# A change to a kernel

A Trainium2 kernel in Tile. Each change is traced through the code before it is run; then its result is given, and at the end why.

## The inputs

From the reference program:

~~~python
D_MODEL = 2048
BATCH = 1
SEQ = 512
DEPTH = 1
MEM_LEN = 256
ROPE_THETA = 500000.0
EPS = 1e-6
Q_BLOCK = 128
NEG = -1e30
NSA_HEADS = 16
NSA_KV_HEADS = 4
NSA_HPG = NSA_HEADS // NSA_KV_HEADS
NSA_DK = 96
NSA_DV = 64
NSA_ROT = NSA_DK // 4
CMP_BLOCK = 32
CMP_STRIDE = 16
SEL_BLOCK = 64
SEL_TOPK = 16
WINDOW = 512
MLA_HEADS = 16
MLA_NOPE = 64
MLA_ROPE = 32
MLA_DV = 64
MLA_Q_RANK = 512
MLA_KV_RANK = 256
XA_HEADS = 4
XA_DIM = 128
D_FF = 4 * D_MODEL
SPLITS = (NSA_HEADS * NSA_DK,
          NSA_KV_HEADS * NSA_DK, NSA_KV_HEADS * NSA_DV,
          NSA_KV_HEADS * NSA_DK, NSA_KV_HEADS * NSA_DV,
          NSA_KV_HEADS * NSA_DK, NSA_KV_HEADS * NSA_DV,
          NSA_HEADS * 3,
          MLA_Q_RANK, MLA_KV_RANK, MLA_ROPE,
          D_MODEL, D_MODEL)
D_IN = (NSA_HEADS * NSA_DK + 3 * NSA_KV_HEADS * (NSA_DK + NSA_DV) + NSA_HEADS * 3
        + MLA_Q_RANK + MLA_KV_RANK + MLA_ROPE + 2 * D_MODEL)
kernel_name = 'hybrid_nsa_mla_gated_block'
~~~

The reference program's inputs, by name, type and shape:

~~~text
x: float32 [1, 512, 2048]
mem: float32 [1, 256, 2048]
g_mix: float32 [1, 2048]
w_in: float32 [1, 2048, 8400]
cmp_pos_k: float32 [1, 32, 96]
cmp_w1_k: float32 [1, 3072, 96]
cmp_w2_k: float32 [1, 96, 96]
cmp_pos_v: float32 [1, 32, 64]
cmp_w1_v: float32 [1, 2048, 64]
cmp_w2_v: float32 [1, 64, 64]
mla_g_q: float32 [1, 512]
mla_w_uq: float32 [1, 512, 1536]
mla_g_kv: float32 [1, 256]
mla_w_uk: float32 [1, 256, 1024]
mla_w_uv: float32 [1, 256, 1024]
w_o_nsa: float32 [1, 1024, 2048]
w_o_mla: float32 [1, 1024, 2048]
w_out: float32 [1, 2048, 2048]
g_xattn: float32 [1, 2048]
g_mem: float32 [1, 2048]
xa_wq: float32 [1, 2048, 512]
xa_wkv: float32 [1, 2048, 1024]
xa_wo: float32 [1, 512, 2048]
g_mlp: float32 [1, 2048]
w_ff1: float32 [1, 2048, 8192]
w_ff2: float32 [1, 8192, 2048]
g_final: float32 [2048]
~~~

## The kernel

This version passes the check below. Parts that the changes do not touch are left out, as marked.

~~~python
from collections import deque
from contextlib import ExitStack
import numpy as np
import concourse.bass as bass
import concourse.tile as tile
from concourse import mybir
F32 = mybir.dt.float32
F32R = mybir.dt.float32r
AF = mybir.ActivationFunctionType
OP = mybir.AluOpType
S, D, DFF, MEM = 512, 2048, 8192, 256
KT = D // 128
# ... lines 13 to 19 left out
N_SLOTS, N_PAIRS, PAIR = 40, 5, 2112
O_KC, O_VC, O_KS, O_VS, O_KW, O_VW, O_G, O_CQ, O_GA, O_GB = (
    1536, 1920, 2176, 2560, 2816, 3200, 3456, 3504, 4304, 6352)
LAG, LEAD = 2, 0.22
# ... lines 24 to 30 stand in the diff
    (("q", 0), ("q", 1), ("q", 2), ("vc", 2), ("vc", 3), ("g", 0)),
    (("ks", 0), ("kw", 0), ("q", 3), ("q", 4), ("vs", 0), ("vw", 0)),
    (("ks", 1), ("kw", 1), ("q", 5), ("q", 6), ("vs", 1), ("vw", 1)),
    (("q", 7), ("q", 8), ("q", 9), ("q", 10), ("q", 11)),
    (("ks", 2), ("kw", 2), ("q", 12), ("q", 13), ("vs", 2), ("vw", 2)),
    (("ks", 3), ("kw", 3), ("q", 14), ("q", 15), ("vs", 3), ("vw", 3)))
# ... lines 37 to 60 left out
G_MIX, G_XA, G_MEM, G_MLP, G_Q, G_KV, G_N = 0, 16, 32, 48, 64, 68, 70
M_PK, M_PV, M_W2K, M_W2V, M_N = 0, 32, 64, 160, 224
O_PART = {"q": 0, "kc": O_KC, "vc": O_VC, "ks": O_KS, "vs": O_VS, "kw": O_KW, "vw": O_VW, "g": O_G}
def part_cols(nm):
    return 48 if nm == "g" else 64 if nm[0] == "v" else 96
def _col(v):
    return np.ascontiguousarray(v.reshape(-1, 128).T)
def _units(a):
    u = {}
    w = a["w_in"][0].reshape(KT, 128, -1)
# ... lines 71 to 151 left out
class Slots:
# ... lines 153 to 155 left out
        self.free, self.of, self.low = deque(range(n)), {}, n
        self.lent, self.out = deque(), {}
        self.puts, self.since = 0, deque([0] * n)
        self.newer = False
    def get(self):
        return self.take(max(0, len(self.free) - KEEP) if self.newer else 0)
# ... lines 162 to 168 left out
    def add(self, pool, n):
        m = self.size
        self.more, self.size = pool, m + n
        self.free.extend(range(m, m + n))
        self.since.extend([self.puts] * n)
    def plain(self):
        if not self.lent or len(self.free) > KEEP and self.since[0] < self.lent[0][1]:
            return self.take(0)
        t = self.lent.popleft()[0]
        self.out[id(t)] = t
        return t
    def put(self, t):
        self.puts += 1
        if id(t) in self.out:
            self.lent.append((self.out.pop(id(t)), self.puts))
        else:
            self.free.append(self.of.pop(id(t))[0])
            self.since.append(self.puts)
    def lend(self, *areas):
        self.puts += 1
        self.lent.extend((t, self.puts) for t in areas)
BLOCKS = ((0, 0), (0, 1), (1, 1), (1, 1), (0, 1), (1, 0), (1, 0))
def dram(tag):
    if tag[0] != "wo":
        return tag
    _, n, c, i = tag
    return "wo", c, *BLOCKS[n], i
class Stream:
    RAW, HLB, LOOK = 2, 3, 4
    def __init__(self, k, dram_w, order, info, first_load=False):
        self.k, self.dram, self.order, self.info = k, dram_w, order, info
# ... lines 200 to 203 left out
        self.late = deque()
        self.log = []
        self.last = len([t for t in order if t[0] not in ("gt", "f1", "f2")]) if order else 0
        self.at, self.user, self.sums = {}, {}, {}
# ... lines 208 to 227 left out
    def done(self, t):
# ... lines 229 to 289 left out
    def trim(self):
        self._low(0)
        i = (self.n - 1) % self.HLB
        for t in [*self.raw, *(t for j, h in enumerate(self.hl) if j != i for t in h)]:
            self.k.slots.put(t)
        self.raw, self.hl = [], [self.hl[i]]
# ... lines 296 to 299 left out
    def get(self, tag):
        n = self.n
        self.n += 1
        if self.order is None:
            self.log.append(tag)
            return HL(*self.hl[0])
        assert self.order[n] == tag, (self.order[n], tag)
        self._split(2 * (n + self.HLB) - 1)
        while self.nl < 2 * n + 2:
            self._low(len(self.late) - 1)
        c = self.info[dram(tag)][1]
        h, l = self.hl[n % self.HLB]
        return HL(h[:, :c], l[:, :c])
# ... lines 313 to 316 left out
def drain(g):
    for _ in g:
        pass
class Side:
# ... lines 321 to 323 left out
        self.post = None
        self.pace = 1.0
        self.acc = self.pacc = 0.0
    def add(self, g):
        self.q.append(g)
    def step(self):
# ... lines 330 to 337 left out
    def end_post(self):
        while self.post is not None:
            self.starved = False
            self.step_post()
            if self.starved and not self.step():
                raise RuntimeError("no area is free")
    def run(self, n, post):
        self.k.tick()
        if post and self.post is not None:
            self.pacc += self.pace
# ... lines 348 to 351 left out
        while self.acc >= 1:
            self.acc -= 1
            if not self.step():
                self.acc = 0
    def drain(self):
        self.end_post()
        while self.step():
            pass
        self.k.settle()
        self.acc = 0
class Layer:
    def __init__(self, tc, ctx, a, order, info):
# ... lines 364 to 379 left out
        self.d_nsa = dr.tile([8, 128, 512], F32, name="d_nsa")
# ... lines 381 to 385 left out
        self.slots = Slots(sp, "s", N_SLOTS, 1024)
        self.pairs = Slots(sp, "d", N_PAIRS - 2, PAIR)
# ... lines 388 to 390 left out
        self.W = Stream(self, a["wts"], self.parts[0], info, True)
        self.bg = None
        cp = self.cp
        self.gains = cp.tile([128, G_N], F32, name="gains")
# ... lines 395 to 400 left out
        self.PP = cp.tile([128, 2560], F32, name="PP")
        self.P = [self.PP[:, 1280 * i:1280 * i + 1280] for i in range(2)]
        self.pi = self.pti = 0
# ... lines 404 to 409 stand in the diff
        t.matmul(ps, a.hr, b.lr, start=False, stop=False)
        t.matmul(ps, a.lr, b.hr, start=False, stop=last)
    def mm_x(self, ps, a, b, first, last):
        t = self.nc.tensor
        t.matmul(ps, a.hr, b.hr, start=first, stop=False)
        t.matmul(ps, a.lr, b.hr, start=False, stop=False)
        t.matmul(ps, a.hr, b.lr, start=False, stop=last)
    def split(self, o, src, scale=None):
        nc = self.nc
        if scale is None:
            nc.scalar.copy(o.hr, src)
            nc.vector.tensor_sub(o.lr, src, o.hi)
        else:
            nc.scalar.activation(o.hr, src, AF.Copy, scale=scale)
            nc.vector.scalar_tensor_tensor(o.lr, src, scale, o.hi, op0=OP.mult, op1=OP.subtract)
# ... lines 425 to 428 left out
    def later(self, kind, runs, f):
        self.lows.append([self.n_mm if kind == "mm" else self.n_st, runs, f, kind])
    def split_late(self, o, src, scale=None, runs=0, kind="st"):
        nc = self.nc
        if scale is None:
            nc.scalar.copy(o.hr, src)
            low = lambda: nc.vector.tensor_sub(o.lr, src, o.hi)
        else:
            nc.scalar.activation(o.hr, src, AF.Copy, scale=scale)
            low = lambda: nc.vector.scalar_tensor_tensor(o.lr, src, scale, o.hi, op0=OP.mult, op1=OP.subtract)
# ... lines 439 to 441 left out
        for _, _, f, _ in now:
# ... lines 443 to 447 left out
    def new_st(self):
        self.n_st += 1
        self.settle(lambda e: e[3] == "st" and e[0] <= self.n_st - 3)
        return self.psst.tile([128, 512], F32, name="st")
# ... lines 452 to 454 left out
    def slot_hl(self, rows=128, n=512):
        t = self.slots.get()
        h = HL(t[:rows, :n], t[:rows, 512:512 + n])
        h.slot = t
        return h
    def put(self, *hs):
        for h in hs:
            t = h.slot if isinstance(h, HL) else h
            (self.pairs if id(t) in self.pairs.of else self.slots).put(t)
    def halves(self, n):
        sl = [self.slots.get() for _ in range((n + 1) // 2)]
        return [sl[i // 2][:, (i % 2) * 512:(i % 2) * 512 + 512] for i in range(n)], sl
# ... lines 467 to 481 left out
        ps = self.new_st()
# ... lines 483 to 487 left out
        ps = self.new_st()
# ... lines 489 to 492 left out
    def sumsq(self, src, k, sq, acc):
        nc = self.nc
        if k == 0:
            nc.scalar.activation(acc, src, AF.Square)
        else:
            nc.scalar.activation(sq, src, AF.Square)
            nc.gpsimd.tensor_add(acc, acc, sq)
# ... lines 500 to 513 left out
    def heads_T(self, n, take):
        for v in range(n):
            while not self.slots.free:
                self.side.starved = True
                yield
            ps = self.new_st()
            for tt in range(4):
                self.nc.tensor.transpose(ps[:96, tt * 128:tt * 128 + 128], self.Rv(tt, 512)[:, v * 96:v * 96 + 96],
                                         self.ident)
            h = self.slot_hl(96)
            self.split_late(h, ps[:96, :], runs=2)
            take(h)
            yield
        self.settle()
    def chunk(self, name, c, ncols, evac, rate, nk=16, per=2, xs=None, on_k=None):
        xs = xs or self.X
        ps = [self.new_mm()[:, :ncols] for _ in range(4)]
# ... lines 531 to 550 left out
    def ft(self, name, f, xs, rate=0.0, n=512, on_k=None, turn=0):
        ps = self.new_mm()[:, :n]
# ... lines 553 to 570 left out
    def scores(self, item):
# ... lines 572 to 593 left out
        def step(i):
# ... lines 595 to 634 left out
    def values(self, item):
# ... lines 636 to 639 left out
        n_groups, st = len(groups), {}
# ... lines 641 to 660 left out
        def pv(n):
            if item["first"] and n == 0:
                self.O = self.new_o()
            for kt in groups[n]:
                first = item["first"] and n == 0 and kt == groups[n][0]
                last = item["last"] and n == n_groups - 1 and kt == groups[n][-1]
                h, a = st[kt]
                v, o = item["v"](kt), self.O[:, a:512]
                if mem:
                    self.mm(o, v, h, first, last)
                    continue
# ... lines 672 to 676 left out
        def step(n):
# ... lines 678 to 681 left out
        return [lambda n=n: step(n) for n in range(n_groups + LAG)]
    def attend(self, items, start=None):
        if start:
            start()
        for it in items:
            a = self.scores(it)
            b = self.values(self.prev) if self.prev else []
            done = self.prev and self.prev.get("done")
            self.prev = it
            for f in merge(a, b, LEAD):
                self.settle(lambda e: e[1] <= 0 or e[3] == "x")
                f()
                yield
            if it.get("read"):
                it["read"]()
            if done:
                done()
    def flush(self):
        for f in self.values(self.prev):
            self.settle(lambda e: e[1] <= 0 or e[3] == "x")
            f()
            yield
        if self.prev.get("done"):
            self.prev["done"]()
        self.prev = None
    def out_pair(self, h, dram):
        def fin(O):
            nc = self.nc
            p = slice(64 * (h % 2), 64 * (h % 2) + 64)
            s = self.ost[:, :]
            nc.scalar.copy(s[p, :], O[0:64, :])
            def rest():
# ... lines 714 to 719 stand in the diff
        nc, a = self.nc, self.a
        self.X = [self.slot_hl() for _ in range(KT)]
        self.xraw, self.xslots = self.halves(8)
# ... lines 723 to 725 left out
        self.W.prime(0)
        nc.scalar.dma_start(self.gains, a["gains"])
# ... lines 728 to 730 left out
        nc.scalar.activation(first, first, AF.Copy, scale=first[:, 0:1])
        self.xload(1)
        self.W.prime(1)
# ... lines 734 to 742 left out
        z, ps = z.bitcast(F32R), self.new_st()
        for _ in range(8):
            self.nc.tensor.matmul(ps, z[:, :128], z, start=True, stop=True)
        self.put(t)
    def new_acc(self):
        s = self.acc_slot = self.slots.get()
        self.acc, self.macc = s[:, :512], s[:, 512:768]
# ... lines 750 to 752 left out
    def xload(self, upto):
        while self.xd <= upto and self.xd < KT:
            self.nc.sync.dma_start(self.xraw[self.xd % 6], self.a["xT"][self.xd])
            self.xd += 1
    def xsplit(self, k):
        self.split(self.X[k], self.xraw[k % 6], self.gains[:, G_MIX + k:G_MIX + k + 1])
    def x0split(self, o):
        self.split(self.X[0][:, o], self.x0[:, 1:513][:, o], self.x0[:, :1])
    def xprep(self, k):
        for j in (1,) if k == 0 else (2,) if k == 1 else (3, 4) if k == 2 else (k + 2,):
            if j < KT:
                self.xsplit(j)
        self.sumsq(self.xraw[k % 6] if k else self.x0[:, 1:513], k, self.xraw[6 + k % 2], self.acc)
# ... lines 766 to 768 left out
    def proj(self):
        nc = self.nc
        kh, kl, self.vc2 = self.KC[:, :PAIR], self.KC[:, PAIR:], self.pairs.get()
# ... lines 772 to 794 left out
        for c, parts in enumerate(CHUNKS):
# ... lines 796 to 801 left out
            self.chunk("P", c, n, evac, 0 if c < 2 else T["r0"] if c == 2 else T["r1"],
                       on_k=on_k0 if c == 0 else on_k1 if c == 1 else None)
# ... lines 804 to 810 left out
    def proj_post(self, c):
# ... lines 812 to 818 left out
        if g is not None:
# ... lines 820 to 822 left out
            kp, vs = self.pairs.get(), self.slots.get()
# ... lines 824 to 862 left out
        if c in READY:
            h0, h1 = READY[c]
            g = h0 // 4
            def start():
# ... lines 867 to 870 left out
                ks, c = self.grp[g][1], self.kcc[:, g * 32:g * 32 + 32]
# ... lines 872 to 887 left out
        ps = self.new_st()
# ... lines 889 to 897 left out
    def compress(self):
# ... lines 899 to 913 left out
        def fetch():
            if not pieces:
                return
            nm, d, p0 = pieces.popleft()
            n = 8 * d
            w1, rw = a["w1" + nm][:, p0 * d:p0 * d + n], self.slots.get()
            nc.sync.dma_start(rw[:d, :n], w1)
            if nm == "v":
                nc.sync.dma_start(rw[64:, :n], w1)
            raws.append((nm, d, p0, rw))
        def split():
            if not raws:
                return
            nm, d, p0, rw = raws.popleft()
            n = 8 * d
            wh = self.slots.get()
            if nm == "k":
                wl = self.slots.get()
                w = HL(wh[:, :n], wl[:, :n])
                nc.scalar.copy(w.hr[:d], rw[:d, :n])
                nc.vector.tensor_sub(w.lr[:d], rw[:d, :n], w.hi[:d])
                ready.append((p0, w, [wh, wl]))
            else:
                w = wh.rearrange("p (t e) -> p t e", t=8)
                r3, wr = rw[:, :n].rearrange("p (t e) -> p t e", t=8), w.bitcast(F32R)
                nc.scalar.copy(wr[:, :, :64], r3)
                nc.vector.tensor_sub(wr[:, :, 64:], r3, w[:, :, :64])
                ready.append((p0, wr, [wh]))
            self.put(rw)
        fetch()
        fetch()
        for _ in range(3):
# ... lines 946 to 949 left out
        for nm, d, w2c in (("k", 96, M_W2K), ("v", 64, M_W2V)):
# ... lines 951 to 989 left out
            yield
        self.put(hs)
    def cmp_taps(self, nm, p0, w, acc):
# ... lines 993 to 995 left out
        for i in range(8):
            late, q = divmod(p0 + i, 16)
            run = slice(132 * q + 6 * late, 132 * q + 6 * late + 126)
            o = slice(2 * late, 2 * late + 126)
            first = p0 + i == 0
            if nm == "k":
# ... lines 1002 to 1005 left out
                yield
            else:
                mm(acc[:, o], w[:, i, :], self.vc2.bitcast(F32R)[:, run], first)
                if i % 2:
                    yield
    def nsa_items(self, g, heads):
        kp, ks, kw, vs, _ = self.grp[g]
        vr, vcr = vs.bitcast(F32R), self.vcc.bitcast(F32R)
        its = []
        for h in heads:
            gate = [lambda i, c=3 * h + b: self.G[:, i, c:c + 1] for b in range(3)]
            q, last = self.q[h], h % 4 == 3
            its.append({"q": q, "k": ks, "gate": gate[1], "cgate": self.G[:, :, 3 * h], "first": True, "last": False,
                        "both": self.grp[g][4],
                        "v": lambda kt: vcr[:, g, :] if kt == 4 else vr[:, kt * 128:kt * 128 + 128]})
            its.append({"q": q, "k": kw, "gate": gate[2], "first": False, "last": True,
                        "fin": self.out_pair(h, self.d_nsa),
# ... lines 1023 to 1025 left out
            if last:
                its[-1]["done"] = lambda: self.put(vs, *([self.nsa_slot] if g == 3 else []))
        return its
    def proj_m(self, rate):
# ... lines 1030 to 1032 left out
        self.cq, self.ckv, self.cpairs = [], [], []
        def evac(c):
            def f(tt, ps):
                nc.scalar.activation(self.Rv(tt, NC_M[c]), ps, AF.Copy, scale=self.rx[:, tt:tt + 1])
            return f
        def post(c):
            for tt in range(4):
                r = self.Rv(tt, 512)
                sq = self.gst
                n = 384 if c == 0 else 128
                nc.scalar.activation(sq[:, :n], r[:, :n], AF.Square, accum_out=self.ssq[:, 4 * c + tt:4 * c + tt + 1])
                if c:
                    nc.scalar.activation(sq[:, 128:384], r[:, 128:384], AF.Square, accum_out=self.ssk[:, tt:tt + 1])
                    self.rope(r[:, 384:416].rearrange("p (n d) -> p n d", n=1), 1, 0, ROT_B, C_CB, C_SB, tt)
                    nc.gpsimd.tensor_copy(r[:, 416:448], r[:, 384:416])
                yield
            for j in range(3):
                ps = self.new_st()
                for tt in range(4):
# ... lines 1052 to 1060 stand in the diff
                yield
            self.settle()
            if c:
                nc.vector.tensor_add(self.ssq[:, :4], self.ssq[:, :4], self.ssq[:, 4:8])
                nc.vector.tensor_scalar(self.ssq[:, 4:8], self.ssk, 2.0, None, op0=OP.mult)
        ml = self.mem_load()
# ... lines 1067 to 1075 stand in the diff
        self.put(self.X[-1])
        drain(ml)
    def mla_q(self, q, rate):
        nc = self.nc
        out = []
        def evac(tt, ps):
            nc.scalar.activation(self.Rv(tt, 384), ps, AF.Copy, scale=self.rq[:, tt:tt + 1])
        def post():
            for tt in range(4):
                self.rope(self.Rv(tt, 384).rearrange("p (n d) -> p n d", n=4), 4, DV, ROT_B, C_CB, C_SB, tt)
                yield
            yield from self.heads_T(4, out.append)
# ... lines 1088 to 1094 stand in the diff
        vv = vs[:, :2048].rearrange("p (h k d) -> p h k d", h=4, k=4)
        def evac(tt, ps):
            sc = self.rkv[:, tt:tt + 1]
            r = self.Rv(tt, 384).rearrange("p (n d) -> p n d", n=4)
            p = ps.rearrange("p (w n d) -> p w n d", w=2, n=4)
            nc.scalar.activation(r[:, :, :64], p[:, 0], AF.Copy, scale=sc)
            nc.gpsimd.tensor_copy(r[:, :, 64:], self.Rv(tt, 512)[:, None, 416:448].to_broadcast([128, 4, 32]))
            hi, lo = vv[:, :, tt, :64], vv[:, :, tt, 64:]
# ... lines 1103 to 1110 stand in the diff
        for j in range(4):
            its.append({"q": qs[j], "k": ks[j], "first": True, "last": True,
                        "fin": self.out_pair(4 * q + j, self.d_mla),
                        "v": lambda kt, o=512 * j: vr[:, o + kt * 128:o + kt * 128 + 128],
                        "read": lambda j=j: self.put(qs[j], ks[j])})
        its[-1]["done"] = lambda: self.put(vs)
        return its
    def wn(self, c, rate, on_k=None):
        nc = self.nc
        st, sl = self.halves(4)
        def evac(tt, ps):
            nc.scalar.copy(st[tt], ps)
            nc.scalar.dma_start(self.d_n[tt][:, 512 * c:512 * c + 512], st[tt])
# ... lines 1124 to 1191 stand in the diff
        for tt in range(4):
            self.nc.sync.dma_start(self.gl[c][tt].rearrange("p (s n) -> p s n", s=2),
                                   self.d_g[tt].rearrange("p (s n) -> p s n", s=2)[:, :, 512 * c:512 * c + 512])
    def mixed(self, c):
        g = self.gl.pop(c)
        for f in range(4):
# ... lines 1198 to 1201 left out
            yield
        self.put(*g)
    def mix(self):
        v = self.nc.vector
        self.rp = [self.pairs.get() for _ in range(4)]
        self.RES = [self.rp[d // 4][:, d % 4 * 512:d % 4 * 512 + 512] for d in range(KT)]
        self.S, self.rows = {}, []
        self.gated(0)
        for c in range(4):
            if c < 3:
                self.gated(c + 1)
            def evac(tt, ps, g=self.gl[c]):
                x = g[tt][:, 512:]
                v.scalar_tensor_tensor(x, x, 1.0, ps, op0=OP.add, op1=OP.mult)
                v.tensor_add(g[tt][:, :512], g[tt][:, :512], x)
            def on_k(k):
                if c > 1 and k == 7:
                    self.s_low(0, c - 2)
                elif c > 1 and k == 6:
                    self.s_high(0, c - 2)
                if c > 1 and k % 2:
                    t = self.slots.get()
                    d = 2 * len(self.rows)
                    self.rows.append(t)
                    for e in range(2):
                        self.nc.sync.dma_start(t[:, 512 * e:512 * e + 512], self.a["xT"][d + e])
            self.chunk("wm", c, 512, evac, 0, nk=8, xs=self.M, on_k=on_k)
            self.side.post = self.mixed(c)
# ... lines 1230 to 1232 left out
    def s_sum(self, n, i):
# ... lines 1234 to 1236 left out
        if n == 1 and i == 0:
            self.mp = self.pairs.get()
# ... lines 1239 to 1241 left out
        elif n == 2:
            v.tensor_sub(m, m, self.part(0, 0, i))
        elif n == 3:
            v.tensor_add(m, m, self.part(0, 1, i))
        elif n == 4:
# ... lines 1247 to 1260 left out
    def w_out(self):
        nc, v = self.nc, self.nc.vector
        banks = [[self.new_mm() for _ in range(4)], None]
        self.acc, sq = self.PP[:, 2048:], [self.PP[:, 512 * i:512 * i + 512] for i in range(2)]
# ... lines 1265 to 1268 left out
        def home(d):
# ... lines 1270 to 1273 left out
            if at == len(self.hp):
                self.hp.append(self.pairs.get())
            return area(self.hp[at], d % 2), None
        def finish():
            d = ready.popleft()
# ... lines 1279 to 1281 left out
            self.split(h, res[d], self.gains[:, G_XA + d:G_XA + d + 1])
            self.sumsq(res[d], len(self.HG) - 1, sq[d % 2], self.acc)
        for n in range(7):
# ... lines 1285 to 1289 left out
            elif n == 6:
                self.put(self.rp[2], self.rp[3])
            for c in range(4):
                ps = banks[which][c]
                for i in range(2):
                    w = self.W.get(("wo", n, c, i))
                    S = self.S.get((n, i))
                    for kk in range(4):
# ... lines 1298 to 1301 left out
                        if kk == 1:
                            self.W.mid()
                            if n == 0 and c == 1:
                                for _ in range(2):
                                    self.side.step_post()
                                if i:
                                    self.side.end_post()
# ... lines 1309 to 1323 left out
        while ready:
# ... lines 1325 to 1327 left out
    def mm7(self, ps, a, b, first, last):
        m = self.nc.tensor.matmul
        m(ps, a.hr, b.hr, start=first, stop=False, skip_group_check=True)
        m(ps, a.hr, b.lr, start=False, stop=False, skip_group_check=True)
# ... lines 1332 to 1355 stand in the diff
        nc = self.nc
        def on1(k):
            if k == 0:
                ps = self.new_st()
                for t in range(2):
                    nc.tensor.matmul(ps[:, t:t + 1], self.macc[:, t * 128:t * 128 + 128], self.ones,
                                     start=True, stop=True)
                nc.vector.tensor_scalar(self.ssq[:, 8:], ps[:, :2], 0.25, None, op0=OP.mult)
        ps = self.ft("mk", h, self.MX, rate, n=256, on_k=on1 if h == 1 else None)
        self.later("mm", 1, lambda: nc.scalar.copy(self.kf[:, h * 256:h * 256 + 256], ps))
    def mem_v(self, rate):
        nc = self.nc
        ps = [self.new_mm() for _ in range(2)]
        for u in range(8):
            w = self.W.get(("mv", u, 0))
            for kk in range(2):
                k = 2 * u + kk
                for i in range(2):
                    self.mm(ps[i], self.MX[k][:, i * 128:i * 128 + 128], w[:, kk * 512:kk * 512 + 512], k == 0, k == 15)
                    self.side.run(rate, i == 1)
                if kk == 0:
                    self.W.mid()
        for i in range(2):
            nc.scalar.copy(self.vf[:, i * 512:i * 512 + 512], ps[i])
    def mem_scale(self):
        nc = self.nc
        t = self.slots.get()
        rbm = t[:, :256]
        self.bcast(self.rm, rbm, 2)
        k = self.kf.rearrange("p (h m) -> p h m", h=4)
        nc.vector.tensor_mul(k, k, rbm[:, None, :].to_broadcast([128, 4, 256]))
        for i in range(2):
            v = self.vf[:, i * 512:i * 512 + 512]
            nc.scalar.activation(v, v, AF.Copy, scale=self.rm[:, i:i + 1])
        self.put(t)
    def cross(self, rate):
        nc = self.nc
        self.pt = [self.slot_hl() for _ in range(LAG + 1)]
        tmp, sl = self.halves(2)
        self.oX = [self.slot_hl() for _ in range(4)]
        ks, vs = ((self.slots.get(), self.slots.get()) for _ in range(2))
        K, V = HL(*ks), HL(*vs)
        raw, qs = [], []
        def query(h):
            t = tmp[h % 2]
            nc.vector.tensor_mul(t, raw[h], self.rbc)
            q = self.slot_hl()
            self.split(q, t)
            qs.append(q)
        def attention(h):
            q = qs[h]
            self.side.add(self.attend([{
                "mem": True, "q": q, "k": K[:, h * 256:h * 256 + 256], "first": True, "last": True,
                "v": lambda kt: V[:, kt * 512 + h * 128:kt * 512 + h * 128 + 128],
                "fin": lambda O: self.split_late(self.oX[h], O, runs=1, kind="o"), "done": lambda: self.put(q)}]))
        def on_k(h, k):
            if h == 0 and k == 0:
                self.split(K, self.kf)
                self.split(V, self.vf)
            elif h == 0 and k == 15:
                self.rx2 = self.col_stats(self.acc, "rx2")
            elif h == 1 and k == 5:
                self.bcast(self.rx2, self.rbc)
                query(0)
            elif h == 1 and k == 9 or h > 1 and k == 4:
                attention(h - 1)
# ... lines 1422 to 1426 left out
        for _ in range(N_PAIRS):
# ... lines 1428 to 1432 left out
        for f in range(4):
            ps = [self.new_mm() for _ in range(4)]
            for h in range(2):
                w = self.W.get(("xo", f, h))
                for kk in range(2):
                    k = 2 * h + kk
                    if f == 0 and k == 3:
                        self.side.drain()
# ... lines 1441 to 1469 left out
    def res_use(self, d, mlp):
        for t in range(2):
            self.nc.scalar.activation(mlp.x(d, t), self.RES[d][:, 256 * t:256 * t + 256], AF.Copy,
                                      scale=self.gains[:, G_MLP + d:G_MLP + d + 1])
class Mlp:
# ... lines 1475 to 1479 left out
    NP = 7 * CH
    N = 8 * NP
# ... lines 1482 to 1486 left out
        k.slots.newer = True
        self.k, self.nc, self.W = k, k.nc, k.W
        self.raw, self.hl, self.chain, self.third = {}, {}, {}, {}
        self.S, self.sums, self.m = {}, {}, None
# ... lines 1491 to 1495 left out
        self.A = {(t, h): [k.slots.plain() for _ in range(2)] for t in range(2) for h in range(2)}
    def x(self, d, t):
        return self.A[t, d // 8][d // 4 % 2][:, d % 4 * 256:d % 4 * 256 + 256]
# ... lines 1499 to 1502 left out
    def load(self, i):
# ... lines 1504 to 1506 left out
        src = self.W.src(tag) if self.W.order is not None else None
        if n in (0, 3, 5):
            t = self.k.slots.plain()
# ... lines 1510 to 1512 left out
            elif n == 3:
                self.third[j] = t
        else:
            t = (self.third if n == 4 else self.chain)[j]
            self.nc.gpsimd.dma_start(t, src, accum_op=OP.add)
# ... lines 1518 to 1527 left out
    def loads(self, upto):
        while self.nl < upto:
            self.load(self.nl)
            self.nl += 1
    def prep(self, i):
        n = self.N
        self.loads(min(i + 2, n))
        while self.nh < min(i + 2, n):
            self.high(self.nh)
            self.nh += 1
        while self.no < min(i + 1, n):
            self.low(self.no)
            self.no += 1
        self.loads(min(i + 2 + LOADS, n))
    def block(self, c, a):
        if c < self.CH:
            t = self.k.slots.plain()
            self.A[a] = [t]
            self.nc.sync.dma_start(t, self.k.d_u[c, a[1], a[0]].rearrange("p k n -> p (k n)"))
    def blocks(self, p):
# ... lines 1548 to 1550 left out
        elif c >= 0:
# ... lines 1552 to 1555 left out
    def add(self, n, h, o):
        v, A = self.adder(), self.A
        if n == 1:
            v.tensor_sub(o, A[1, 0][h], A[1, 1][h])
        elif n == 2:
            v.tensor_sub(o, self.m[h], A[0, 0][h])
        elif n == 3:
# ... lines 1563 to 1579 stand in the diff
                self.m = [self.k.slots.plain()]
            t = self.m[0]
            self.add(n, 0, t)
        x = HL(self.k.slots.get(), self.k.slots.get())
        self.nc.scalar.copy(x.hr, t)
        self.S[p, h] = (x, t)
    def stat_low(self, p, h):
        x, t = self.S[p, h]
        self.nc.vector.tensor_sub(x.lr, t, x.hi)
        n, put = self.kind(p), self.k.put
        if p >= self.NP:
            if n == 4:
                put(*self.m, *self.A[0, 0], *self.A[1, 0])
            elif n >= 5:
                put(t)
        else:
            if p == 4:
                put(self.A[1, 0][h])
            if p >= self.NP - 7:
                put(t)
    def ahead(self, step):
        if step < 2:
            self.stat(0, step)
            self.prep(step - 1)
        else:
            self.stat_low(0, step - 2)
            self.prep(step - 1)
    def run(self, out):
        k = self.k
        if self.W.order is None:
            self.W.log += [("f1", c, h, b, i) for c in range(8) for h in range(2) for b in range(2) for i in range(4)]
            self.W.log += [("f2", t, h) for t in range(DFF // 128) for h in range(2)]
        for t in range(4):
            self.jobs.append((3 + 3 * t, lambda t=t: self.res_T(3, t)))
# ... lines 1614 to 1618 left out
        for p in range(last):
# ... lines 1620 to 1633 left out
            for j in range(4):
                i = 4 * p + j
                while self.jobs and (self.jobs[0][0] <= i or i == 4 * self.NP + 3):
                    self.jobs.popleft()[1]()
# ... lines 1638 to 1685 left out
        m(ps, a.hr, b.hr, start=first, stop=False, skip_group_check=True)
        m(ps, a.hr, b.lr, start=False, stop=False, skip_group_check=True)
        m(ps, a.lr, b.hr, start=False, stop=last, skip_group_check=True)
# ... lines 1689 to 1691 left out
        _, blk, sign = self.USE[n]
# ... lines 1693 to 1715 left out
    def use2(self, p, ps, ts=range(2)):
        n = self.kind(p)
        _, (a, b), sign = self.USE[n]
# ... lines 1719 to 1740 left out
        ps, u = self.bank() if q == 3 else k.new_st() if t % 2 else k.new_o(), self.half()
# ... lines 1742 to 1750 left out
        ps, u = self.bank(), self.us[self.nu % 6]
# ... lines 1752 to 1773 left out
    def end(self, p, X, r):
# ... lines 1775 to 1793 left out
        r2 = self.rstd([2], between=lambda: v.tensor_add(self.row(3, 0), X[2], self.row(3, 0)))
# ... lines 1795 to 1797 left out
        for e, ps in enumerate((X[3][:, :256], y[:, :256])):
# ... lines 1799 to 1816 left out
        self.times(2, r2, 640, 1024)
        nc.sync.dma_start(self.out[2][:, 640:1024], self.R[2, 0][:, 640:])
        h, q, t, r = (self.cols[:, i:i + 1] for i in range(22, 26))
        nc.scalar.activation(q, cs[1], AF.Sqrt, scale=1.0 / D, bias=c)
        v.scalar_tensor_tensor(h, cs[1], -0.5 / D, ch, op0=OP.mult, op1=OP.add)
        v.reciprocal(q, q)
        v.scalar_tensor_tensor(t, q, h, q, op0=OP.mult, op1=OP.mult)
        v.scalar_tensor_tensor(r, t, 1.5, q, op0=OP.add, op1=OP.mult)
        ends = ((0, 256), (256, 1024))
        for i, (a, b) in enumerate(((0, 128), (128, 512), (512, 1024))):
            self.times(3, r, a, b)
            nc.sync.dma_start(self.out[3][:, a:b], self.R[3, 0][:, a:b])
            if i < 2:
                a, b = ends[i]
                x = self.R[3, 1][:, a:b]
                nc.scalar.activation(x, x, AF.Copy, scale=r)
# ... lines 1833 to 1839 left out
    def rstd(self, ts, name=None, between=None):
# ... lines 1841 to 1843 left out
        nc.vector.tensor_reduce(s, self.cols[:, 4 * ts[0]:4 * ts[0] + 4 * n].rearrange("p (t q) -> p t q", q=4),
                                axis=mybir.AxisListType.X, op=OP.add)
# ... lines 1846 to 1848 left out
    def scaled(self, t, b, r, queue):
        x, nc = self.R[t, b], self.nc
        nc.scalar.activation(x, x, AF.Copy, scale=r)
# ... lines 1852 to 1859 left out
class Gates(Mlp):
    CH = 4
    NP = 7 * CH
    N = 4 * NP
# ... lines 1864 to 1866 left out
    def __init__(self, k):
        k.slots.newer = True
        self.k, self.nc, self.W = k, k.nc, k.W
        self.raw, self.hl, self.chain, self.third = {}, {}, {}, {}
        self.S, self.sums, self.m, self.C = {}, {}, None, {}
# ... lines 1872 to 1874 left out
    def adder(self):
        return self.nc.gpsimd
    def tag(self, p, h, b, j):
# ... lines 1878 to 1919 stand in the diff
        for t in k.lent:
            k.pairs.put(t)
    def part(self, p, j, ps, ts):
# ... lines 1923 to 1925 left out
        for t in range(2):
            for i in range(2):
                o = (2 * j + i) % 4 * 256 + 128 * t
                self.mm(ps[t], S[:, o:o + 128], B[:, 512 * i:512 * i + 512], first and i == 0, last and i == 1)
                if self.tail:
                    k.side.run(self.rate, False)
# ... lines 1932 to 1941 stand in the diff
        if j % 2:
            k.put(S.hi, S.lo)
    def rows(self, dram, blk, c):
        a, b = blk
        o = 1024 * c + 512 * b
        return dram[2 * a:2 * a + 2, :, o:o + 512].rearrange("t p n -> p t n")
    def before(self, c, n):
        if c < 2 and n > 2:
# ... lines 1950 to 1956 stand in the diff
            C[blk] = self.k.slots.plain()
        for t in range(2):
            o = C[blk][:, 512 * t:512 * t + 512]
            if n < 3:
                nc.scalar.copy(o, ps[t])
                continue
            if n == 3:
                nc.vector.tensor_sub(o, ps[t], o)
            elif n == 4:
                nc.vector.tensor_sub(o, o, ps[t])
            elif n == 5:
                nc.vector.tensor_add(o, ps[t], o)
            tt = 2 * blk[0] + t
            nc.scalar.activation(o, ps[t] if n == 6 else o, AF.Tanh, scale=self.half_rx[:, tt:tt + 1])
        if n < 3:
            return
        o = C.pop(blk)
        if c < 2:
# ... lines 1975 to 1981 stand in the diff
        k.gl = {}
        m = k.load_o(k.d_mla, k.M)
        for _ in m:
            yield
        W = Stream(k, k.a["wts"], k.parts[1], k.info)
        W.log = k.W.log
        k.W = W
        k.W.prime(2)
        yield
        k.W.mid()
        yield
        k.W.mid()
        yield
def _emit(tc, ctx, a, order, info):
# ... lines 1996 to 1998 left out
    L.proj_m(T["r2"])
    L.side.pace = 1.0
    g = L.mla()
    L.W.end()
    g.run(T["rt"])
# ... lines 2004 to 2007 left out
def _host(inputs):
    a = {k: np.asarray(v) for k, v in inputs.items()}
    u = _units(a)
    L = _emit(_Null(), _Null(), {k: _Null() for k in ("xT", "x0", "memT", "gains", "cst", "sml", "w1k", "w1v", "wts", "gfin", "out")},
              None, None)
    order = L.W.log
    kept = list(dict.fromkeys(dram(t) for t in order))
    assert len(set(order)) == len(order) and len(kept) == len(u)
# ... lines 2016 to 2024 left out
    sml[:96, M_PK:M_PK + 32] = a["cmp_pos_k"][0].T
    sml[:64, M_PV:M_PV + 32] = a["cmp_pos_v"][0].T
    sml[:96, M_W2K:M_W2K + 96] = a["cmp_w2_k"][0]
    sml[:64, M_W2V:M_W2V + 64] = a["cmp_w2_v"][0]
    gains = np.concatenate([_col(a[n][0]) for n in ("g_mix", "g_xattn", "g_mem", "g_mlp")]
                           + [_col(a["mla_g_q"][0]), _col(a["mla_g_kv"][0])], 1)
    arrays = {
        "xT": np.ascontiguousarray(a["x"][0].T.reshape(KT, 128, S)),
        "x0": np.ascontiguousarray(np.concatenate([gains[:, :1], a["x"][0].T[:128]], 1)),
        "memT": np.ascontiguousarray(a["mem"][0].T.reshape(8, 2, 128, MEM).transpose(0, 2, 1, 3).reshape(8, 128, 512)),
        "wts": wts, "gfin": np.ascontiguousarray(a["g_final"]), "gains": np.ascontiguousarray(gains), "cst": _consts(), "sml": sml,
# ... lines 2036 to 2039 left out
def kernel(**inputs):
    import concourse.bacc as bacc
    from concourse.bass_utils import run_bass_kernel_spmd
# ... lines 2043 to 2052 left out
~~~

## The check

Each version is built for the chip and then run in the instruction-level simulator with its race detector on. The run must end, and the outputs must be finite and agree with the reference within bounds. A version can fail by a data race, a semaphore race, a deadlock, NaN or inf, wrong values, a read of memory that it has not written, or a refusal by the build. The simulator fills memory that was never written with NaN and refuses most reads of bytes that still belong to an earlier tile. Tile gives a tile its slot at its first write; tiles of one tag take their slots in the order in which the code first writes them, while other ready work may be reordered; a deadlock over slots is found when the kernel is built. The race detector takes semaphore waits and drains, with what follows from them, as order. Queue order serves between TensorE's matmuls and transposes, except in the row-tile case below; on another engine it does not order a compute instruction's write after an earlier compute instruction's read, whatever the distance. It also counts as data races, when nothing orders them, two engines on one PSUM bank and 32-partition quadrant, reads included; two matmuls from different row tiles of one tiling mode into one bank and quadrant; and two Pool instructions in which different Q7 cores both read or both write the same 16 partitions, the cores being counted from each operand's start partition. A wait on an engine's compute instruction covers its earlier compute instructions. Most reads of SBUF or PSUM bytes last written under another tensor's name are refused, padding included.

## Change 1, to the kernel above

~~~diff
--- before.py
+++ after.py
@@ -24,7 +24,7 @@
 AH = 3
 KEEP = 4
 AHEAD, LOADS = 3, 3
-T = dict(pace=0.75, r0=3.7, r1=4.05, r2=4.0, rk=1.1, ru=2.6, rw=3.4, rt=0.8)
+T = dict(pace=0.75, r0=3.7, r1=4.05, r2=3.0, rk=1.15, ru=2.9, rv=3.7, r3=2.6, rw=3.9, rt=0.9)
 NC_M = (384, 416)
 CHUNKS = (
     (("kc", 0), ("kc", 1), ("kc", 2), ("kc", 3), ("vc", 0), ("vc", 1)),
@@ -404,6 +404,7 @@
         self.prev = None
         self.side = Side(self)
         self.lows, self.n_st, self.n_mm = [], 0, 0
+        self.stored = set()
     def mm(self, ps, a, b, first, last):
         t = self.nc.tensor
         t.matmul(ps, a.hr, b.hr, start=first, stop=False)
@@ -714,6 +715,7 @@
                 nc.vector.tensor_add(s[p, :], O[64:128, :], s[p, :])
                 if h % 2:
                     nc.scalar.dma_start(dram[h // 2], s)
+                    self.stored.add((id(dram), h // 2))
             self.later("o", 1, rest)
         return fin
     def start(self):
@@ -1052,9 +1054,9 @@
                     nc.tensor.transpose(ps[:, tt * 128:tt * 128 + 128], self.Rv(tt, 512)[:, j * 128:j * 128 + 128],
                                         self.ident)
                 f = c * 3 + j
-                if f % 2 == 0:
-                    self.cpairs.append(self.pairs.get())
-                t, o = self.cpairs[-1], 1024 * (f % 2)
+                if f % 2 == 0 or f > 3:
+                    self.cpairs.append((self.pairs if f < 4 else self.slots).get())
+                t, o = self.cpairs[-1], 1024 * (f % 2) if f < 4 else 0
                 h = HL(t[:, o:o + 512], t[:, o + 512:o + 1024])
                 self.split_late(h, ps, self.gains[:, G_Q + f:G_Q + f + 1], runs=2)
                 (self.cq if f < 4 else self.ckv).append(h)
@@ -1067,9 +1069,7 @@
         def on_k(k):
             if k:
                 self.put(self.X[k - 1])
-            if k > 4:
-                for _ in range(2):
-                    next(ml, None)
+            next(ml, None)
         for c in range(2):
             self.chunk("M", c, NC_M[c], evac(c), rate, on_k=on_k if c else None)
             self.side.post = post(c)
@@ -1088,7 +1088,7 @@
         self.chunk("uq", q, 384, evac, rate, nk=4, xs=self.cq)
         self.side.post = post()
         return out
-    def mla_kv(self, q, rate):
+    def mla_kv(self, q, qs, rate):
         nc = self.nc
         out = []
         vs = self.pairs.get()
@@ -1103,8 +1103,12 @@
             nc.scalar.activation(hi.bitcast(F32R), p[:, 1], AF.Copy, scale=sc)
             nc.vector.scalar_tensor_tensor(lo.bitcast(F32R), p[:, 1], sc, hi, op0=OP.mult, op1=OP.subtract)
         self.chunk("ukv", q, 512, evac, rate, nk=2, xs=self.ckv)
-        self.side.post = self.heads_T(4, out.append)
-        return out, vs
+        def post():
+            yield from self.heads_T(4, out.append)
+            self.side.add(self.attend(self.mla_items(q, qs, out, vs)))
+            if q == 3:
+                self.side.add(self.flush())
+        self.side.post = post()
     def mla_items(self, q, qs, ks, vs):
         its = []
         vr = vs.bitcast(F32R)
@@ -1124,68 +1128,66 @@
         self.chunk("wn", c, 512, evac, rate, nk=8, xs=self.N, on_k=on_k)
         self.put(*sl)
     def mla(self):
-        nc = self.nc
-        self.side.add(self.flush())
         self.kf, self.vf = self.slots.get(), self.slots.get()
         for h in range(2):
             self.mem_k(h, T["rk"])
         self.mem_v(T["rk"])
-        self.side.drain()
         r = self.rsqrt(self.ssq, 10, 512, "rq", room=self.gst)
         self.rq, self.rkv, self.rm = r[:, :4], r[:, 4:8], r[:, 8:]
-        self.N = []
-        self.bg = nsa = self.load_o(self.d_nsa, self.N)
-        qs = self.mla_q(0, 0)
-        self.bg = None
-        self.mem_k(2, 0)
-        ks, vs = self.mla_kv(0, 0)
-        self.mem_k(3, 0)
-        self.side.drain()
+        qs = self.mla_q(0, T["ru"])
+        self.mem_k(2, T["rk"])
+        self.mla_kv(0, qs, T["rv"])
+        self.mem_k(3, T["rk"])
         self.put(self.macc_slot, *self.mslots)
         self.mem_scale()
-        self.bg = nsa
-        for q in range(4):
-            self.side.add(self.attend(self.mla_items(q, qs, ks, vs)))
-            if q < 3:
-                qs = self.mla_q(q + 1, T["ru"])
-            if q == 0:
+        self.N = []
+        self.bg = self.load_o(self.d_nsa, self.N)
+        for q in range(1, 4):
+            qs = self.mla_q(q, T["ru"] if q > 1 else T["r3"])
+            self.mla_kv(q, qs, T["rw"] if q > 1 else T["r3"])
+            if q == 1:
                 drain(self.bg)
                 self.bg = None
-            if q < 3:
-                self.wn(q, T["rw"])
-                ks, vs = self.mla_kv(q + 1, T["rw"])
-                self.side.drain()
-        self.side.add(self.flush())
-        self.side.end_post()
+            self.wn(q - 1, T["rw"])
         self.put(*self.cpairs, *self.R)
         self.lent = []
+        self.lend()
+        g = Gates(self)
+        self.bg = g.fetch()
+        def on_k(k):
+            if k:
+                self.put(self.N[k - 1])
+            if k == 5:
+                drain(self.bg)
+                g.loads(4)
+            if k == 6:
+                self.W.trim()
+            if k > 5:
+                g.ahead(k - 6)
+        self.wn(3, T["rw"], on_k)
+        self.put(self.N[-1])
+        self.bg = None
+        return g
+    def lend(self):
         while self.pairs.free:
             t = self.pairs.get()
             self.lent.append(t)
             self.slots.lend(t[:, :1024], t[:, 1024:2048])
-        g = Gates(self)
-        self.bg = g.fetch()
-        def on_k(k):
-            for _ in range(2):
-                next(self.bg, None)
-            if k == 6:
-                drain(self.bg)
-                self.W.trim()
-            if k > 5:
-                g.ahead(k - 6)
-        self.wn(3, T["rw"], on_k)
-        self.put(*self.N)
-        self.bg = None
-        return g
-    def load_o(self, dram, out):
-        st, sl = self.halves(2)
-        for j in range(8):
-            self.nc.sync.dma_start(st[j % 2], dram[j])
-            if j:
-                self.split(out[-1], st[(j - 1) % 2])
-            out.append(self.slot_hl())
+    def load_o(self, dram, out, lag=3):
+        while len(self.slots.free) < 2:
             yield
-        self.split(out[-1], st[1])
+        st, sl = self.halves(4)
+        for j in range(8 + lag):
+            if j < 8:
+                while (id(dram), j) not in self.stored:
+                    yield
+                self.nc.sync.dma_start(st[j % 4], dram[j])
+            if j >= lag:
+                while not self.slots.free:
+                    yield
+                out.append(self.slot_hl())
+                self.split(out[-1], st[(j - lag) % 4])
+            yield
         self.put(*sl)
     def gated(self, c):
         self.gl[c] = [self.slots.get() for _ in range(4)]
@@ -1332,24 +1334,27 @@
         m(ps, a.lr, b.hr, start=False, stop=last, skip_group_check=True)
     def mem_load(self):
         nc = self.nc
-        self.MX = []
-        self.mslots = []
+        self.MX, self.mslots = [], []
+        while len(self.slots.free) < 3:
+            yield
         st, sl = self.halves(6)
-        self.macc, self.macc_slot = st[4][:, :256], sl[2]
-        for j in range(3):
-            nc.sync.dma_start(st[j], self.a["memT"][j])
-        for j in range(8):
-            b = st[j % 4]
-            if j + 3 < 8:
-                nc.sync.dma_start(st[(j + 3) % 4], self.a["memT"][j + 3])
-            self.mslots.append(self.slots.get())
+        self.macc_slot, self.macc, sq = sl[2], st[4][:, :256], st[5]
+        for j in range(8 + 3):
+            if j < 8:
+                nc.sync.dma_start(st[j % 4], self.a["memT"][j])
+            if j < 3:
+                continue
+            j -= 3
+            while not self.slots.free:
+                yield
+            t = self.slots.get()
+            self.mslots.append(t)
             for e in range(2):
-                k = 2 * j + e
-                x, s = b[:, e * 256:e * 256 + 256], self.mslots[j][:, 512 * e:512 * e + 512]
+                k, x, s = 2 * j + e, st[j % 4][:, 256 * e:256 * e + 256], t[:, 512 * e:512 * e + 512]
                 h = HL(s[:, :256], s[:, 256:])
                 self.split(h, x, self.gains[:, G_MEM + k:G_MEM + k + 1])
+                self.sumsq(x, k, sq[:, e * 256:e * 256 + 256], self.macc)
                 self.MX.append(h)
-                self.sumsq(x, k, st[5][:, e * 256:e * 256 + 256], self.macc)
                 yield
         self.put(*sl[:2])
     def mem_k(self, h, rate):
@@ -1563,17 +1568,19 @@
             v.tensor_add(o, self.m[h], A[0, 1][h])
         elif n == 4:
             v.tensor_sub(o, A[0, 0][h], A[1, 0][h])
+    def fresh(self, n, h):
+        if h == 0:
+            self.sums[n] = [self.k.slots.plain() for _ in range(2)]
+        self.add(n, h, self.sums[n][h])
+        if h:
+            self.m = self.sums[n]
     def stat(self, p, h):
         n, first = self.kind(p), p < self.NP
         if self.SIDE[n]:
             t = self.A[self.SIDE[n]][h]
         elif first:
             if p < 7:
-                if h == 0:
-                    self.sums[n] = [self.k.slots.plain() for _ in range(2)]
-                self.add(n, h, self.sums[n][h])
-                if h:
-                    self.m = self.sums[n]
+                self.fresh(n, h)
             t = self.sums[n][h]
         else:
             if n == 1:
@@ -1878,42 +1885,64 @@
         return "gt", p // 7, h, b, j
     def fetch(self):
         k, nc = self.k, self.nc
-        st, sl = k.halves(4)
-        self.A = {(t, h): [k.slots.plain() for _ in range(2)] for h in range(2) for t in range(2)}
-        for d in range(3):
-            nc.sync.dma_start(st[d % 4], k.a["xT"][d])
-        for d in range(KT):
-            if d + 3 < KT:
-                nc.sync.dma_start(st[(d + 3) % 4], k.a["xT"][d + 3])
+        self.A = {}
+        for h in range(2):
             for t in range(2):
-                nc.scalar.activation(self.x(d, t), st[d % 4][:, 256 * t:256 * t + 256], AF.Copy,
-                                     scale=k.gains[:, G_MIX + d:G_MIX + d + 1])
-            yield
-        k.put(*sl)
+                self.A[t, h] = [k.slots.plain() for _ in range(2)]
+                for i in range(2):
+                    d = 8 * h + 4 * i
+                    nc.sync.dma_start(self.A[t, h][i].rearrange("p (k n) -> p k n", k=4),
+                                      k.a["xT"][d:d + 4, :, 256 * t:256 * t + 256].rearrange("k p n -> p k n"))
+        for h in range(2):
+            for t in range(2):
+                yield
+                for i in range(2):
+                    d = G_MIX + 8 * h + 4 * i
+                    x = self.A[t, h][i].rearrange("p (k n) -> p k n", k=4)
+                    nc.gpsimd.tensor_mul(x, x, k.gains[:, d:d + 4][:, :, None].to_broadcast([128, 4, 256]))
+        self.presum(1)
+    def presum(self, n):
+        if n > 4:
+            return
+        self.m = self.sums.get(n - 1)
+        self.sums[n] = [self.k.slots.plain() for _ in range(2)]
+        for h in range(2):
+            self.add(n, h, self.sums[n][h])
+    def fresh(self, n, h):
+        pass
     def ahead(self, step):
+        if step:
+            self.stat_low(0, step - 1)
         self.stat(0, step)
         self.prep(step)
-        self.stat_low(0, step)
     def run(self, rate):
         k = self.k
         if self.W.order is None:
             self.W.log += [("gt", c, h, b, i) for c in range(4) for h in range(2) for b in range(2) for i in range(4)]
         sets = [[k.new_mm() for _ in range(2)] for _ in range(2)]
         self.tail, self.rate = True, rate
-        self.late = self.after()
+        self.late, self.done = self.after(), deque()
         for p in range(self.NP):
             c, n = divmod(p, 7)
             ps = sets[(self.USE[n][0] + c) % 2]
             self.before(c, n)
+            if p < 4:
+                self.presum(p + 2)
             for j in range(4):
+                if p == j == 0:
+                    self.stat_low(0, 1)
                 self.prep(4 * p + j + AHEAD)
                 if p + 1 < self.NP:
                     (self.stat_low if j % 2 else self.stat)(p + 1, j // 2)
                 self.part(p, j, ps, range(2))
                 if p > self.NP - 6:
                     next(self.late, None)
-            self.use(c, n, ps)
+            while self.done and self.done[0][0] < p:
+                k.put(self.done.popleft()[1])
+            self.use(p, c, n, ps)
         drain(self.late)
+        while self.done:
+            k.put(self.done.popleft()[1])
         k.slots.newer = False
         assert len(k.slots.lent) == 2 * len(k.lent) + 2 and not k.slots.out
         k.slots.lent.clear()
@@ -1932,10 +1961,7 @@
                     if not k.side.q:
                         k.side.drain()
                         k.put(*k.pt, k.og_slot)
-                        while k.pairs.free:
-                            a = k.pairs.get()
-                            k.lent.append(a)
-                            k.slots.lend(a[:, :1024], a[:, 1024:2048])
+                        k.lend()
                         k.slots.lend(k.PP[:, :1024], k.PP[:, 1024:2048])
                         self.tail = False
         k.put(B.hi, B.lo)
@@ -1950,7 +1976,7 @@
             self.w = self.k.slots.plain()
             self.nc.sync.dma_start(self.w.rearrange("p (t n) -> p t n", t=2), self.rows(self.k.d_n, self.USE4[n], c))
     USE4 = {3: (0, 1), 4: (1, 1), 5: (0, 0), 6: (1, 0)}
-    def use(self, c, n, ps):
+    def use(self, p, c, n, ps):
         nc, C = self.nc, self.C
         _, blk, sign = self.USE[n]
         if n in (0, 1, 2, 6):
@@ -1975,7 +2001,7 @@
             nc.vector.scalar_tensor_tensor(o, o, 1.0, self.w, op0=OP.add, op1=OP.mult)
             self.k.put(self.w)
         nc.scalar.dma_start(self.rows(self.k.d_g, blk, c), o.rearrange("p (t n) -> p t n", t=2))
-        self.k.put(o)
+        self.done.append((p, o))
     def after(self):
         k = self.k
         k.M = []
~~~

### Trace

1. Hunks in order.
- `T`: new rates, `rv` and `r3` added.
- Layer: `self.stored`, a set of (id, pair) filled in `out_pair.rest` after the DMA to DRAM.
- `proj_m`: `ckv` halves 4 and 5 move from a pair to one slot each; `mem_load` is stepped once per k from k = 0.
- `mla_kv`: takes `qs`; its post now also queues the attention, and the flush for q = 3.
- `mla`: the first `flush`, three `side.drain()` calls and one `end_post` go; projections run with side work; the `wn(3)` on_k changes.
- `lend`, `load_o`: new lending helper; gated loads, four halves, lag 3.
- `mem_load`: lag-3 loop with waits for free slots.
- Mlp `stat`: `fresh` split out.
- Gates: `fetch` by four-tile DMAs and Pool multiplies, `presum`, shifted `stat_low`, `o` returned through `self.done`.

2. `proj_m` shapes. f = 0 takes a pair at offset 0, f = 1 the same pair at 1024, and f = 2 and 3 do the same on the next pair. f = 4 and f = 5 each take a slot with o = 0, giving `t[:, 0:512]` and `t[:, 512:1024]`. A slot is 1024 wide. The later `self.put(*self.cpairs, ...)` picks the owner by `id(t) in self.pairs.of`. Closed.

3. `mem_load`. j = 0, 1, 2 load st[0..2] and continue. j = 3 loads st[3], then processes block 0 from st[0]. j = 4 reloads st[0] after both halves of block 0 were read in program order. j = 10 processes block 7 from st[3]. `sumsq(x, 0, ...)` writes `macc` first. Can `drain(ml)` spin forever? It needs 3 + 8 = 11 slots, and the X puts return 16 (15 in `on_k`, one before the drain). It ends unless other takers use more than the surplus.

4. `load_o`. Question: is a DRAM read emitted ahead of its write? `while (id(dram), j) not in self.stored: yield` stands before the DMA, and the add to `stored` follows `nc.scalar.dma_start(dram[h // 2], s)`. Program order is therefore write, then read. With lag 3, j = 3 loads st[3] and splits st[0]; j = 4 loads st[0] afterwards; j = 10 splits st[7 % 4 = 3]. Could `drain(self.bg)` at q = 1 spin? Pair 7 of `d_nsa` needs the last NSA item's values, which run in the first MLA item through `self.prev`. That attention is queued by `mla_kv(0)`'s post, and the chunks of q = 1 run side work at 2.6. The exact step count sits in lines left out.

5. `mla_kv`'s post. `qs` is filled by `mla_q`'s post. `mla_items` indexes `qs[j]` and `ks[j]` after `yield from self.heads_T`, so `ks` has four entries. `qs` needs the earlier post to have ended before the new one is installed; the chunk body is left out, yet post(0) of `proj_m` reads R that chunk 1's evac overwrites, so the chunk has to end it in the passing version. Pairs: two in `cpairs` plus at most three `vs` make five, if the NSA pair is back.

6. Removed drains. `Side.drain` does `self.end_post()`, steps the queue empty and calls `self.k.settle()`, which runs every deferred closure. What relied on each?
- First one, before `rsqrt`: needs post(1) of `proj_m` to have written `ssq`. `mem_k(0)`, `mem_k(1)` and `mem_v` lie between. `mem_v` alone makes 16 `run(rate, True)` calls, against about seven yields in post(1). Plausible.
- Last one: it stood between `mem_k(3, 0)` and `self.mem_scale()`.

7. Following that last one. `mem_k` ends with `self.later("mm", 1, lambda: nc.scalar.copy(self.kf[:, h * 256:h * 256 + 256], ps))`. `later` only appends to `self.lows`. The new order is:
- `self.mem_k(3, T["rk"])` appends the entry for kf[:, 768:1024] with runs = 1, kind "mm".
- `self.put(self.macc_slot, *self.mslots)` only moves handles.
- `self.mem_scale()` calls `slots.get()`, then `bcast`, then `nc.vector.tensor_mul(k, k, rbm...)` over all four heads of kf.

Does something emit the copy before the multiply? `new_st` settles only entries with `e[3] == "st"`, so a "mm" entry stays. `heads_T`'s closing `self.settle()` belongs to the post installed before `mem_k(3)`. It has four head steps and an end, so it is normally used up inside the 16 k steps of `mem_k(3)`, before the entry exists. No `side.run`, hence no `tick`, stands between the append and the multiply. The body of `bcast` is partly left out; its printed line takes an st bank, and nothing printed settles "mm" entries there.

8. Consequence. Heads 0 to 2 were copied earlier: the copy of head 2 has the chunk of `mla_kv(0)` and the run of `mem_k(3)` behind it. Head 3's multiply acts on whatever the slot held in columns 768:1024. The deferred copy is emitted later, in the q = 1 work, and writes the raw projection over it. `cross` then does `self.split(K, self.kf)` with head 3's keys missing the factor `rm` per memory row. Tile orders the multiply and the later copy by program order, so this is no race. The slot is one of 40 long-lived tiles, used earlier under the same name, so its old bytes are most likely written and finite; the multiply's result is overwritten in any case. Softmax logits of one of four cross heads are then scaled by each memory row's rms. The multi-pass splitting shows the kernel aims near fp32 accuracy, so this should be visible.

9. Gates `fetch`. d = 8h + 4i covers 0, 4, 8, 12; `x(d, t)` reads `A[t, d // 8][d // 4 % 2]` at `d % 4 * 256`, matching "p (k n)". The Pool multiply has SBUF operands only, all from partition 0, so each core keeps its own 16 partitions. GpSimd may not touch PSUM by the Trainium skill's PSUM page, and none is touched. `[128, 4, 1]` broadcast to 256 fits.

10. `presum`. fetch: sums[1]. p = 0: m = sums[1], sums[2]. p = 1: m = sums[2], sums[3]. p = 2: sums[4] = A[0,0] - A[1,0], ahead of `put(self.A[1, 0][h])`, which runs in `stat_low(4, h)` during p = 3. p = 3: `n > 4` returns. `stat(1, 0)` in p = 0 reads sums[1], already made. The low part for (0, 1) is issued at p = j = 0 before `part`. All consistent.

11. `done` and lending. `o` of step p goes back after a later p, the rest after `drain(self.late)`, ahead of the assert. Five pairs give 2·5 + 2 areas. `N[k-1]` is put once its k has passed, and `N[-1]` at the end. The slot margin at `g.loads(4)` before `trim` depends on unseen lines.

12. Weighing. Certain on every schedule, from the printed lines, is the order in step 7: the head-3 `kf` copy is emitted after `mem_scale` has run. Build-time dangers (an empty slot deque, `drain(self.bg)` spinning) are only possible and hang on hidden counts. What could save the version is a full settle hidden in `bcast`. The forecast is finite outputs that differ from the reference through the cross attention of head 3.

Verdict before the run: it gives wrong values (chance of passing: 30 in 100).

### Result

The version read memory that it had not written, or went out of bounds.

~~~text
RuntimeError: Attempt to read data for sbuf tensor s18_5098 (id: 299) accessed memory that's potentially conflicting with
  - s18_115 (line 165, 
~~~

## Trying a fix

Step 7 found the order. `s18_5098` is most likely `kf`, and `mem_scale` reads its head-3 columns unwritten. `s18_115`, from line 165, is an earlier tile of that slot; the list is cut. Step 8 wrongly assumed one name per slot. The copy must precede the multiply.

~~~diff
--- before.py
+++ after.py
@@ -1139,4 +1139,5 @@
         self.mla_kv(0, qs, T["rv"])
         self.mem_k(3, T["rk"])
+        self.settle(lambda e: e[3] == "mm")
         self.put(self.macc_slot, *self.mslots)
         self.mem_scale()
~~~

The new line emits every pending "mm" closure, so all four heads of `kf` are written before `mem_scale` multiplies them, and no later copy overwrites head 3. The drain stays removed and attention stays queued. The line takes no slot. What remains is what the first fault may have hidden: slot counts around `g.loads(4)`, the lending assert, and posts that must end before `rsqrt` and before `self.R` is returned. A pass is more likely than not. Chance of passing: 70 in 100.

The patched version passed the check.

The run confirms that emitting the "mm" copy before `mem_scale` removes the refusal; the patched version was not run on a chip. That the call emits every pending "mm" entry was a guess, since the body of `settle` is left out. No printed line names `s18_5098` as `kf`, but the added line is the only difference between the refused version and the one that passed. The patch cures the fault: the copy now precedes the multiply. It gives up only that copy's delay into later work. The slot counts and the other removed drains passed together, and no hunk was tested alone.

## Why change 1 failed

The rule comes from the statement of the check: most reads of bytes last written under another tensor's name are refused. Before the change the `self.side.drain()` ahead of `self.mem_scale()`, which calls `self.k.settle()`, put the copy of head 3 before the multiply.

A chip would be harmed too (not run). The code orders the multiply first and the raw copy later, so head 3's memory keys reach `cross` without the factor `rm`.

The trace in hindsight. Step 7 found the real order. Step 8 went wrong on its outcome: "used earlier under the same name, so its old bytes are most likely written and finite". It treated the slots as 40 lasting tiles and did not check this.

The printed `put` does `self.free.append(self.of.pop(id(t))[0])`. It drops the tile and returns only a slot number. The body of `take` is not printed, but two names that share one slot prefix in the message fit a new tile at each `get`. The multiply is then a refused read, met before any value is compared. Step 12 carried the error on with "finite outputs".

Step 6 also calls the drain before `self.mem_scale()` the "Last one"; it is the second of the three removed, and the last one stood in the q loop after `self.mla_kv(q + 1, T["rw"])`.

Step 12's fear of an empty slot deque or a spinning `drain(self.bg)` did not come true in the patched version.

To carry over. When a change removes a drain that also flushed deferred writes, list every queued closure and check that it is emitted before the first read of its target. If it is not, and the bytes read were last written under an earlier tile of that slot, expect the simulator to refuse the read before any wrong value shows.
